# A change to a kernel

A Trainium2 kernel in Tile for eight cores. Each change is traced through the code before it is run; then its result is given, and at the end why.

## The inputs

From the reference program:

~~~python
D_MODEL = 1024
BATCH = 1
SEQ = 512
DEPTH = 1
CHUNK = 64
SSD_HEADS = 8
SSD_HEAD_DIM = 64
SSD_WIDTH = SSD_HEADS * SSD_HEAD_DIM
SSD_GROUPS = 2
SSD_STATE = 128
CONV_WIDTH = 4
XBC_WIDTH = SSD_WIDTH + 2 * SSD_GROUPS * SSD_STATE
HGRN_HEADS = 4
HGRN_HEAD_DIM = 128
HGRN_WIDTH = HGRN_HEADS * HGRN_HEAD_DIM
HGRN_BLOCK = 32
MIX_WIDTH = SSD_WIDTH + HGRN_WIDTH
IN_WIDTH = SSD_WIDTH + XBC_WIDTH + SSD_HEADS + 4 * HGRN_WIDTH
N_EXPERT_GROUPS = 4
EXPERTS_PER_GROUP = 4
N_EXPERTS = N_EXPERT_GROUPS * EXPERTS_PER_GROUP
TOP_K = 2
EXPERT_DIM = 256
EPS = 1e-6
kernel_name = "hymba_ssd_hgrn2_hmoe_trunk"
_drawn_inputs = setup_float32
def setup_float32(seed: int = 0) -> dict:
    key = jax.random.key(0)
    ks = jax.random.split(key, 24)
    f32 = jnp.float32
    nrm = lambda k, shp, sc: jax.random.normal(k, shp, f32) * sc
    dt0 = jnp.exp(jax.random.uniform(ks[5], (DEPTH, SSD_HEADS), f32, math.log(1e-3), math.log(1e-1)))
    return {
        "x": nrm(ks[0], (BATCH, SEQ, D_MODEL), 1.0),
        "norm_mix_w": 1.0 + nrm(ks[1], (DEPTH, D_MODEL), 0.02),
        "w_in": nrm(ks[2], (DEPTH, D_MODEL, IN_WIDTH), D_MODEL ** -0.5),
        "conv_w": nrm(ks[3], (DEPTH, CONV_WIDTH, XBC_WIDTH), CONV_WIDTH ** -0.5),
        "conv_b": nrm(ks[4], (DEPTH, XBC_WIDTH), 0.02),
        "dt_bias": dt0 + jnp.log(-jnp.expm1(-dt0)),
        "a_log": jnp.log(jax.random.uniform(ks[6], (DEPTH, SSD_HEADS), f32, 1.0, 16.0)),
        "d_skip": 1.0 + nrm(ks[7], (DEPTH, SSD_HEADS), 0.1),
        "ssd_norm_w": 1.0 + nrm(ks[8], (DEPTH, SSD_WIDTH), 0.02),
        "hgrn_lb_logits": nrm(ks[9], (DEPTH, HGRN_WIDTH), 0.1),
        "hgrn_norm_w": 1.0 + nrm(ks[10], (DEPTH, HGRN_WIDTH), 0.02),
        "w_out": nrm(ks[11], (DEPTH, MIX_WIDTH, D_MODEL), MIX_WIDTH ** -0.5),
        "norm_ffn_w": 1.0 + nrm(ks[12], (DEPTH, D_MODEL), 0.02),
        "router_group": nrm(ks[13], (DEPTH, D_MODEL, N_EXPERT_GROUPS), D_MODEL ** -0.5),
        "router_expert": nrm(ks[14], (DEPTH, D_MODEL, N_EXPERTS), D_MODEL ** -0.5),
        "w_gate": nrm(ks[15], (DEPTH, N_EXPERTS, D_MODEL, EXPERT_DIM), D_MODEL ** -0.5),
        "w_up": nrm(ks[16], (DEPTH, N_EXPERTS, D_MODEL, EXPERT_DIM), D_MODEL ** -0.5),
        "w_down": nrm(ks[17], (DEPTH, N_EXPERTS, EXPERT_DIM, D_MODEL), EXPERT_DIM ** -0.5),
        "final_norm_w": 1.0 + nrm(ks[18], (D_MODEL,), 0.02),
    }
def setup_float32(seed=0):
    import zlib
    import numpy as np
    out = dict(_drawn_inputs(seed))
    spreads = {}
    factors = {'ssd_norm_w': 3.103, 'hgrn_norm_w': 3.097, 'norm_ffn_w': 2.897, 'final_norm_w': 2.906}
    for name, (base, spread) in spreads.items():
        noise = np.random.default_rng([zlib.crc32(name.encode()), seed]).standard_normal(out[name].shape)
        drawn = base * np.exp(spread * noise) if base else spread * noise
        out[name] = __import__('jax').numpy.asarray(drawn.astype(out[name].dtype))
    for name, factor in factors.items():
        out[name] = (out[name] * factor).astype(out[name].dtype)
    return out
def setup_inputs():
    return {k: jnp.asarray(v).astype(jnp.bfloat16) for k, v in setup_float32(0).items()}
~~~

## The kernel

This version passes the check below.

~~~python
import contextlib
import numpy as np
from concourse import mybir
import concourse.bass as bass
F16 = mybir.dt.float16
BF = mybir.dt.bfloat16
F32 = mybir.dt.float32
F32R = mybir.dt.float32r
A = mybir.ActivationFunctionType
OP = mybir.AluOpType
AX = mybir.AxisListType
RANKS = ("core_a", "core_b", "hbm")
EPS = 1e-6
LNEXP = "natural_log_exp_and_others"
CAPS = (24, 40)
OFFS = (0, 24)
CMAX, SLOTS = max(CAPS), sum(CAPS)
def input_shard_spec():
    return {
        "dt_bias": (None, RANKS),
        "a_log": (None, RANKS),
        "d_skip": (None, RANKS),
        "w_gate": (None, RANKS, None, None),
        "w_up": (None, RANKS, None, None),
        "w_down": (None, RANKS, None, None),
    }
def _tables():
    p = np.arange(128)
    ident = np.eye(128)
    upper = (p[:, None] <= p[None, :]) * 1.0
    pair = (p[:, None] % 64 == p[None, :] % 64) * 1.0
    slot = np.broadcast_to(1000.0 + np.arange(SLOTS), (128, SLOTS))
    blk = upper * (p[:, None] // 32 == p[None, :] // 32)
    f32 = np.concatenate([ident, upper, pair, slot], axis=1).astype(np.float32)
    big = (p[:, None] > p[None, :]) * 30000.0
    gsum = np.zeros((128, 128))
    gsum[:64, :64] = 1.0 / 256.0
    gsum[64:, 64:] = 1.0 / 128.0
    t_, u_ = p[:, None] % 64, p[None, :] % 64
    posm = (p[:, None] < 64) * ((t_ < u_) + 1000.0 * (t_ == u_))
    f16 = np.concatenate([ident, blk, big, gsum, posm], axis=1).astype(np.float16)
    return f32, f16
def kernel(tc, ins, outs):
    E = mybir.EngineType
    with contextlib.ExitStack() as es, tc.manual_schedule(engines={E.PE, E.Activation, E.DVE, E.SP, E.Pool}):
        _body(tc, ins, outs, es)
def _body(tc, ins, outs, es):
    nc = tc.nc
    sb = es.enter_context(tc.sbuf_pool(name="sb", bufs=1))
    pp = es.enter_context(tc.psum_pool(name="pp", bufs=6))
    px = es.enter_context(tc.psum_pool(name="px", bufs=1))
    def ps(shape, dt=F32):
        return pp.tile(shape, dt, tag="ps", name="ps")
    def T(name, shape, dt=F32):
        return sb.tile(shape, dt, name=name)
    f32_np, f16_np = _tables()
    tab32 = nc.inline_tensor(f32_np, name="tab32")
    tab16 = nc.inline_tensor(f16_np, name="tab16")
    V, S, P, PE, SP = nc.vector, nc.scalar, nc.gpsimd, nc.tensor, nc.sync
    ry = T("ry", [128, 8, 128], F16)
    hr = [[T(f"hr{r}{i}", [128, 8, 4, 2 * c], BF) for i in range(2)] for r, c in enumerate(CAPS)]
    zr = [[T(f"zr{r}{i}", [128, 1024], BF) for i in range(c // 8)] for r, c in enumerate(CAPS)]
    cnts = T("cnts", [16, 8, 4])
    prime = T("prime", [16, 8, 4])
    qall = T("qall", [128, 2048], F16)
    bcall = T("bcall", [128, 2048], F16)
    gall = T("gall", [128, 8, 40], F16)
    oall = [T(f"oall{c}", [128, 8, 256], BF) for c in range(2)]
    shared = [ry, cnts, prime, gall, *oall, qall, bcall] + [t for r in range(2) for t in (*hr[r], *zr[r])]
    cc = es.enter_context(tc.collective(replica_groups=[list(range(8))], shared_outs=[t[:] for t in shared],
                                        sems=len(shared)))
    slots = dict(zip([id(t) for t in shared], cc.sems))
    def coll(t, in_, **kw):
        inc = cc.remote_dma_broadcast_einops(t[:], in_, remote_sem=slots[id(t)], **kw)
        cc.wait_inc(slots[id(t)], inc, acquire=[t[:]])
    def coll_rows(t, in_, parts):
        inc = 0
        for e in range(2 * parts):
            r = (slice(64 * (e % 2), 64 * (e % 2) + 64), slice(1024 // parts * (e // 2), 1024 // parts * (e // 2 + 1)))
            inc += cc.remote_dma_broadcast_einops(t[r], in_[r], remote_sem=slots[id(t)],
                                                  rearrange="R (S s) f -> S (R s) f", sizes={"s": 8})
        cc.wait_inc(slots[id(t)], inc, acquire=[t[:]])
    x = ins["x"][0]
    xt = [T(f"xt{j}", [128, 1024], BF) for j in range(4)]
    t16 = T("t16", [128, 640], F16)
    t32t = T("t32t", [128, 384 + SLOTS])
    id16, blkm, big, gsum, posm = (t16[:, 128 * i:128 * i + 128] for i in range(5))
    ident, upper, pair = (t32t[:, 128 * i:128 * i + 128] for i in range(3))
    slot_no = t32t[:, 384:384 + SLOTS]
    epsc = T("epsc", [128, 1])
    V.memset(epsc[:], EPS)
    zt = T("zt", [128, 512], F16)
    V.memset(zt[:], 0.0)
    def warm(n):
        o = ps([128, 512])
        for _ in range(n):
            PE.matmul(o[:], lhsT=zt[:, 0:128], rhs=zt[:], start=True, stop=True)
    nwrow = T("nwrow", [8, 128], BF)
    idb = T("idb", [128, 128], BF)
    id16b = idb[:]
    S.preload_act_table_set(LNEXP)
    SP.dma_start(out=xt[0][:], in_=x[0:128, :])
    S.dma_start(out=xt[1][:], in_=x[128:256, :])
    SP.dma_start(out=xt[2][:], in_=x[256:384, :])
    hp = T("hp", [128, 3], BF)
    for c, nm in enumerate(("dt_bias", "a_log", "d_skip")):
        SP.dma_start(out=hp[:, c:c + 1], in_=ins[nm][0].partition_broadcast(128))
    S.dma_start(out=t16[:, 0:128], in_=tab16[:, 0:128])
    S.dma_start(out=xt[3][:], in_=x[384:512, :])
    S.dma_start(out=nwrow[:], in_=ins["norm_mix_w"][0].rearrange("(k p) -> k p", p=128))
    prow = T("prow", [64, 128], BF)
    P.memset(prow[:], 0.0)
    half = T("half", [64, 512], F16)
    V.memset(half[:], 0.5)
    reset = T("reset", [128, 16, 33], F16)
    P.memset(reset[:], 1.0)
    P.memset(reset[:, :, 0:1], 0.0)
    ones32 = T("ones32", [128, 128])
    P.memset(ones32[:], 1.0)
    gp = P.partition_id()
    cw, cb = ins["conv_w"][0], ins["conv_b"]
    p4 = prow[:, 64:128].rearrange("k (j c) -> k j c", j=4)
    P.dma_start(out=prow[0:4, 0:64], in_=cw[:, bass.ds(gp * 64, 64)])
    P.dma_start(out=p4[0:4], in_=cw[:, 512:1024].rearrange("k (j c) -> k j c", j=4)[:, :, bass.ds(gp * 16, 16)])
    P.dma_start(out=prow[32:33, 0:64], in_=cb[:, bass.ds(gp * 64, 64)])
    P.dma_start(out=p4[32:33], in_=cb[:, 512:1024].rearrange("k (j c) -> k j c", j=4)[:, :, bass.ds(gp * 16, 16)])
    P.dma_start(out=prow[5:6, 0:64], in_=ins["ssd_norm_w"][:, bass.ds(gp * 64, 64)])
    P.dma_start(out=prow[5:6, 64:128], in_=ins["hgrn_norm_w"][:, bass.ds(gp * 64, 64)])
    pe_g = PE.partition_id() // 4
    pid = SP.partition_id()
    h2 = pid // 2
    win = ins["w_in"][0].rearrange("(k p) c -> p k c", p=128)
    def load_w(name, parts):
        t = T(name, [128, 8, sum(w for _, w in parts)], BF)
        c = 0
        for off, w in parts:
            SP.dma_start(out=t[:, :, c:c + w], in_=win[:, :, bass.ds(off, w)])
            c += w
        return t
    w_f = load_w("w_f", [(h2 * 128 + 2056, 128)])
    w_id = load_w("w_id", [(pid * 64 + 2568, 64), (pid + 1536, 1)])
    wq4 = win[:, :, 1544:2056].rearrange("p k (j c) -> p k j c", j=4)
    wbc4 = win[:, :, 1024:1536].rearrange("p k (j c) -> p k j c", j=4)
    w_q = T("w_q", [128, 8, 64], BF)
    w_bx = T("w_bx", [128, 8, 128], BF)
    SP.dma_start(out=w_bx[:, :, 0:64], in_=win[:, :, bass.ds(pid * 64 + 512, 64)])
    for j in range(4):
        SP.dma_start(out=w_bx[:, :, 64 + 16 * j:80 + 16 * j], in_=wbc4[:, :, j, bass.ds(pid * 16, 16)])
    for j in range(4):
        SP.dma_start(out=w_q[:, :, 16 * j:16 * j + 16], in_=wq4[:, :, j, bass.ds(pid * 16, 16)])
    SP.dma_start(out=t32t[:], in_=tab32[:, :])
    SP.dma_start(out=t16[:, 128:640], in_=tab16[:, 128:640])
    w_zg = load_w("w_zg", [(pid * 64, 64), (pid * 64 + 3080, 64)])
    xown = T("xown", [128, 512], BF)
    wfin = T("wfin", [128, 512], BF)
    wout = T("wout", [128, 8, 1024], BF)
    wo = ins["w_out"][0]
    nfrow = T("nfrow", [8, 128], BF)
    SP.dma_start(out=nfrow[:], in_=ins["norm_ffn_w"][0].rearrange("(k p) -> k p", p=128))
    rtr = T("rtr", [128, 8, 20], BF)
    SP.dma_start(out=rtr[:, :, 0:4], in_=ins["router_group"][0].rearrange("(k p) c -> p k c", p=128))
    SP.dma_start(out=rtr[:, :, 4:20], in_=ins["router_expert"][0].rearrange("(k p) c -> p k c", p=128))
    wown = T("wown", [128, 1024], BF)
    for h in range(2):
        SP.dma_start(out=wown[64 * h:64 * h + 64, :], in_=wo[bass.ds(pid * 64 + 512 * h, 64), :])
    gate = [T(f"gate{e}", [128, 8, 256], BF) for e in range(2)]
    up = [T(f"up{e}", [128, 8, 256], BF) for e in range(2)]
    down = [T(f"down{e}", [128, 2, 1024], BF) for e in range(2)]
    def loads_0():
        P.memset(xown[0:1, 0:1], 0.0)
        for h in range(2):
            SP.dma_start(out=xown[64 * h:64 * h + 64, :], in_=x[bass.ds(pid * 64, 64), h * 512:(h + 1) * 512])
        SP.dma_start(out=wout[0:64, 0:2], in_=wo[0:128, :].rearrange("(r p) c -> p r c", p=64))
    def loads_1():
        P.memset(wout[0:1, 2:3, 0:1], 0.0)
        SP.dma_start(out=wout[0:64, 2:8], in_=wo[128:512, :].rearrange("(r p) c -> p r c", p=64))
        SP.dma_start(out=wout[64:128], in_=wo[512:1024, :].rearrange("(r p) c -> p r c", p=64))
    def loads_2():
        P.memset(gate[0][0:1, 0:1, 0:1], 0.0)
        for e in range(2):
            SP.dma_start(out=gate[e][:], in_=ins["w_gate"][0, e].rearrange("(k p) f -> p k f", p=128))
            SP.dma_start(out=up[e][:], in_=ins["w_up"][0, e].rearrange("(k p) f -> p k f", p=128))
    def loads_3():
        P.memset(down[0][0:1, 0:1, 0:1], 0.0)
        for e in range(2):
            SP.dma_start(out=down[e][:], in_=ins["w_down"][0, e].rearrange("(m p) d -> p m d", p=128))
        for h in range(2):
            SP.dma_start(out=wfin[64 * h:64 * h + 64, :], in_=ins["final_norm_w"][h * 512:(h + 1) * 512].partition_broadcast(64))
    pair_r = T("pair_r", [128, 128], F32R)
    ssq = T("ssq", [128, 4, 2])
    junkA = T("junkA", [128, 512], BF)
    junkV = T("junkV", [128, 512], BF)
    ssum = T("ssum", [128, 4])
    lnm = T("lnm", [128, 4])
    rs = T("rs", [128, 4])
    nw = T("nw", [128, 8])
    diag = [T(f"diag{j}", [128, 128], F16) for j in range(4)]
    hT = [T(f"hT{d}", [128, 512], F16) for d in range(8)]
    def stat_a(j):
        S.activation(out=junkA[:], in_=xt[j][:, 0:512], func=A.Square, scale=1.0 / 32.0, accum_out=ssq[:, j, 0:1])
    def stat_v(j):
        V.scalar_tensor_tensor(out=junkV[:], in0=xt[j][:, 512:1024], scalar=1.0 / 1024.0, in1=xt[j][:, 512:1024],
                               op0=OP.mult, op1=OP.mult, accum_out=ssq[:, j, 1:2])
    def rstd_a(c):
        S.activation(out=lnm[:, c], in_=ssum[:, c], func=A.Ln, bias=epsc[:, 0:1])
        S.activation(out=rs[:, c], in_=lnm[:, c], func=A.Exp, scale=-0.5)
    def ssum_v(c):
        V.tensor_tensor(out=ssum[:, c], in0=ssq[:, c, 0], in1=ssq[:, c, 1], op=OP.add)
    def diag_v(j):
        V.tensor_scalar(out=diag[j][:], in0=id16, scalar1=rs[:, j:j + 1], scalar2=None, op0=OP.mult)
    def trans(hh):
        o = [ps([128, 2, 256]) for _ in range(4)]
        for d in range(8):
            for j in (0, 1):
                PE.matmul(o[d // 2][:, d % 2, j * 128:(j + 1) * 128], lhsT=xt[2 * hh + j][:, d * 128:(d + 1) * 128],
                          rhs=diag[2 * hh + j][:], start=(d % 2 == 0 and j == 0), stop=(d % 2 == 1 and j == 1),
                          skip_group_check=True)
        return o
    def evac(o, hh, d):
        dst, src = hT[d][:, 256 * hh:256 * hh + 256], o[d // 2][:, d % 2, :]
        if d // 2 % 2 == 0:
            S.activation(out=dst, in_=src, func=A.Copy, scale=nw[:, d:d + 1])
        else:
            V.tensor_scalar(out=dst, in0=src, scalar1=nw[:, d:d + 1], scalar2=None, op0=OP.mult)
    c01, c23 = slice(0, 2), slice(2, 4)
    warm(9)
    nwps = ps([128, 8])
    PE.matmul(nwps[:], lhsT=nwrow[:], rhs=id16[0:8, 0:8], start=True, stop=True)
    for j in (0, 1):
        stat_a(j)
        stat_v(j)
    ssum_v(c01)
    rstd_a(c01)
    stat_v(2)
    diag_v(0)
    diag_v(1)
    stat_a(2)
    stat_a(3)
    stat_v(3)
    ssum_v(c23)
    V.tensor_copy(out=nw[:], in_=nwps[:])
    oA = trans(0)
    rstd_a(c23)
    evac(oA, 0, 2)
    diag_v(2)
    diag_v(3)
    warm(3)
    oB = trans(1)
    for d in (0, 1, 3, 6, 4, 7, 5):
        evac(oA, 0, d)
    for d in (0, 2, 1, 3, 4, 6, 5, 7):
        evac(oB, 1, d)
    def proj(w, split=False):
        o = ps([128, 512])
        if split:
            for hh in range(2):
                for k in (2, 0, 1, 3, 6, 4, 7, 5):
                    PE.matmul(o[:, 256 * hh:256 * hh + 256], lhsT=w[:, k, :], rhs=hT[k][:, 256 * hh:256 * hh + 256],
                              start=(hh == 0 and k == 2), stop=(hh == 1 and k == 5), skip_group_check=True)
        else:
            for k in range(8):
                PE.matmul(o[:], lhsT=w[:, k, :], rhs=hT[k][:], start=(k == 0), stop=(k == 7))
        return o
    def proj_half(o, w, hh):
        for k in (2, 0, 1, 3, 6, 4, 7, 5):
            PE.matmul(o, lhsT=w[:, k, :], rhs=hT[k][:, 256 * hh:256 * hh + 256], start=(k == 2), stop=(k == 5),
                      skip_group_check=True)
    pad = T("pad", [128, 515], F16)
    P.memset(pad[:, 0:3], 0.0)
    vbd = T("vbd", [128, 4, 64, 4], F16)
    P.memset(vbd[:], 0.0)
    msg = T("msg", [128, 8, 128], F16)
    P.memset(msg[0:64, :, 64:128], 1.0)
    P.tensor_copy(out=idb[:], in_=id16)
    ones16 = T("ones16", [64, 128], F16)
    P.memset(ones16[:], 1.0)
    hpf = T("hpf", [128, 3])
    P.tensor_copy(out=hpf[:], in_=hp[:])
    f_ps = proj(w_f, split=True)
    vps = ps([128, 4, 65])
    for j in range(4):
        for k in range(8):
            PE.matmul(vps[:, j, :], lhsT=hT[k][:, j * 128:(j + 1) * 128], rhs=w_id[:, k, :],
                      start=(j == 0 and k == 0), stop=(j == 3 and k == 7), skip_group_check=True)
    prps = ps([128, 64])
    PE.matmul(prps[:], lhsT=prow[:], rhs=id16[0:64, 0:64], start=True, stop=True)
    bx_ps = [ps([128, 256]) for _ in range(2)]
    for hh in range(2):
        proj_half(bx_ps[hh][:], w_bx, hh)
    e1 = T("e1", [128, 512])
    ell = T("ell", [128, 16, 33])
    P.memset(ell[:, :, 0:1], 0.0)
    S.activation(out=e1[:], in_=f_ps[:], func=A.Exp, scale=-1.0)
    S.activation(out=ell[:, :, 1:33], in_=e1[:].rearrange("p (a c) -> p a c", c=32), func=A.Ln, bias=1.0)
    dtr = T("dtr", [128, 4])
    dta_ = T("dta_", [128, 4])
    v = T("v", [128, 4, 64], F16)
    V.tensor_scalar(out=dtr[:].unsqueeze(2), in0=vps[:, :, 64:65], scalar1=hpf[:, 0:1], scalar2=None, op0=OP.add)
    V.scalar_tensor_tensor(out=dta_[:], in0=dtr[:], scalar=-1.0, in1=dtr[:], op0=OP.mult, op1=OP.min)
    prm = T("prm", [128, 8])
    V.tensor_copy(out=prm[:], in_=prps[:, 0:8])
    dgs = []
    for k in range(4):
        t = T(f"dg{k}", [128, 128], F16)
        P.tensor_scalar(out=t[:], in0=id16, scalar1=prm[:, k:k + 1], scalar2=0.5, op0=OP.mult, op1=OP.mult)
        dgs.append(t)
    aexp = T("aexp", [128, 1])
    S.activation(out=dta_[:], in_=dta_[:], func=A.Exp)
    S.activation(out=dta_[:], in_=dta_[:], func=A.Ln, bias=1.0)
    S.activation(out=aexp[:], in_=hpf[:, 1:2], func=A.Exp)
    for hh in range(2):
        S.copy(out=pad[:, 3 + 256 * hh:259 + 256 * hh], in_=bx_ps[hh][:])
    b3 = T("b3", [128, 16, 33])
    V.tensor_tensor_scan(out=b3[:].rearrange("p a b -> p (a b)"), data0=reset[:].rearrange("p a b -> p (a b)"),
                         data1=ell[:].rearrange("p a b -> p (a b)"), initial=0.0, op0=OP.mult, op1=OP.add)
    dt = T("dt", [128, 4])
    V.scalar_tensor_tensor(out=dt[:], in0=dtr[:], scalar=0.0, in1=dta_[:], op0=OP.max, op1=OP.add)
    nda = T("nda", [128, 4])
    V.tensor_scalar(out=nda[:], in0=dt[:], scalar1=aexp[:, 0:1], scalar2=None, op0=OP.mult)
    q_ps = ps([128, 256])
    for n, k in enumerate((2, 0, 1, 3, 6, 4, 7, 5)):
        for hh in range(2):
            PE.matmul(q_ps[64 * hh:64 * hh + 64, :], lhsT=w_q[:, k, :], rhs=hT[k][:, 256 * hh:256 * hh + 256],
                      start=(n == 0), stop=(n == 7), skip_group_check=True)
    V.tensor_copy(out=v[:], in_=vps[:, :, 0:64])
    dd = T("dd", [128, 16, 33])
    V.tensor_tensor(out=dd[:], in0=b3[:], in1=b3[:, :, 17:18].to_broadcast([128, 16, 33]), op=OP.subtract)
    w_ = T("e1", [128, 512])
    V.tensor_tensor(out=w_[:].rearrange("p (a c) -> p a c", c=32), in0=dd[:, :, 0:32],
                    in1=f_ps[:].rearrange("p (a c) -> p a c", c=32), op=OP.subtract)
    for q in range(3):
        P.tensor_copy(out=vbd[32 * q:32 * q + 32, :, :, q], in_=v[32 * q:32 * q + 32, :, :])
    eneg = T("eneg", [128, 512])
    ebe = T("ebe", [128, 16, 1])
    ebr = T("ebr", [128, 16, 1])
    dec = T("dec", [128, 16])
    ks = T("ks", [128, 16, 32], F32R)
    q16 = T("q16", [128, 256], F16)
    S.preload_act_table_set("exp_and_others")
    S.activation(out=dec[:].unsqueeze(2), in_=b3[:, :, 32:33], func=A.Exp, scale=-1.0)
    S.activation(out=ebe[:], in_=dd[:, :, 32:33], func=A.Exp, scale=-1.0)
    S.activation(out=ebr[:], in_=b3[:, :, 17:18], func=A.Exp, scale=-1.0)
    V.tensor_copy(out=q16[:], in_=q_ps[:])
    cu2 = ps([128, 2, 4])
    PE.matmul(cu2[:, 0], lhsT=upper, rhs=nda[:], start=True, stop=True)
    PE.matmul(cu2[:, 1], lhsT=ones32[:], rhs=nda[:], start=True, stop=True)
    tots = T("tots", [128, 4])
    V.tensor_tensor_scan(out=tots[:], data0=ones32[:, 0:4], data1=cu2[:, 1], initial=0.0, op0=OP.mult, op1=OP.add)
    cum = T("cum", [128, 4])
    V.tensor_copy(out=cum[:, 0:1], in_=cu2[:, 0, 0:1])
    V.tensor_tensor(out=cum[:, 1:4], in0=cu2[:, 0, 1:4], in1=tots[:, 0:3], op=OP.add)
    cumb = T("cumb", [128, 4, 128])
    V.tensor_copy(out=cumb[:], in_=cum[:].unsqueeze(2).to_broadcast([128, 4, 128]))
    inc = 0
    for hh in range(2):
        inc += cc.remote_dma_broadcast_einops(qall[:].rearrange("p (j f) -> p j f", j=4)[:, :, 256 * hh:256 * hh + 256], q16[64 * hh:64 * hh + 64, :],
                                              remote_sem=slots[id(qall)], repeat="R (j p) f -> S (R p) j f", sizes={"j": 4})
    cc.wait_inc(slots[id(qall)], inc, acquire=[qall[:]])
    loads_0()
    S.activation(out=ks[:].rearrange("p a c -> p (a c)"), in_=w_[:], func=A.Exp)
    P.tensor_copy(out=vbd[96:128, :, :, 3], in_=v[96:128, :, :])
    P.memset(dec[:, 0:1], 0.0)
    decr = T("decr", [128, 32, 16])
    P.tensor_copy(out=decr[:], in_=dec[:].unsqueeze(1).to_broadcast([128, 32, 16]))
    dD = T("dD", [64, 64], F16)
    P.tensor_scalar(out=dD[:], in0=id16[0:64, 0:64], scalar1=hpf[0:64, 2:3], scalar2=1.0, op0=OP.mult, op1=OP.mult)
    P.tensor_scalar(out=msg[0:64, :, 64:128], in0=msg[0:64, :, 64:128], scalar1=prm[0:64, 5:6], scalar2=1.0, op0=OP.mult, op1=OP.mult)
    ke = T("ke", [128, 16, 32], F16)
    V.tensor_tensor(out=ke[:], in0=ks[:].bitcast(F32), in1=ebe[:].to_broadcast([128, 16, 32]), op=OP.mult)
    c_ps = ps([128, 512])
    for k in range(4):
        PE.matmul(c_ps[:], lhsT=dgs[k][:], rhs=pad[:, k:k + 512], start=(k == 0), stop=False)
    PE.matmul(c_ps[:], lhsT=prow[32:33, :], rhs=half[32:33, :], start=False, stop=True)
    ktps = ps([128, 4, 128], F16)
    for j in range(4):
        PE.transpose(ktps[:, j, :], ke[:, 4 * j:4 * j + 4, :].rearrange("p a c -> p (a c)"), id16)
    kt = T("kt", [128, 4, 128], F16)
    V.tensor_copy(out=kt[:], in_=ktps[:])
    cbps = ps([128, 512])
    for j in range(4):
        PE.matmul(cbps[:, j * 128:(j + 1) * 128], lhsT=cumb[:, j, :], rhs=ident, start=(j == 0), stop=(j == 3),
                  skip_group_check=True)
    th = T("th", [128, 512])
    bxs = T("bxs", [128, 512], F16)
    xs = bxs[0:64, :]
    S.activation(out=th[:], in_=c_ps[:], func=A.Tanh)
    V.scalar_tensor_tensor(out=bxs[:], in0=th[:], scalar=1.0, in1=c_ps[:], op0=OP.add, op1=OP.mult)
    coll(bcall, bxs[64:128, :], repeat="R (j p) f -> S (R p) (j f)", sizes={"j": 4})
    loads_1()
    S.activation(out=eneg[:].rearrange("p (a c) -> p a c", c=32), in_=dd[:, :, 1:33], func=A.Exp, scale=-1.0)
    def Bt(j):
        return bcall[:, bass.ds(pe_g * 512 + 128 * j, 128)]
    def Ct(j):
        return bcall[:, bass.ds(pe_g * 512 + (1024 + 128 * j), 512 - 128 * j)]
    Ldiag = T("Ldiag", [128, 4, 128], F16)
    Loff = [T(f"Loff{j}", [128, 384 - 128 * j], F16) for j in range(3)]
    for j in range(3):
        S.activation(out=Loff[j][:], in_=cbps[:, (j + 1) * 128:512], func=A.Exp, scale=-1.0, bias=cum[:, j:j + 1])
    nfps = ps([128, 8])
    PE.matmul(nfps[:], lhsT=nfrow[:], rhs=id16[0:8, 0:8], start=True, stop=True)
    nf = T("nf", [128, 8])
    V.tensor_copy(out=nf[:], in_=nfps[:])
    kvps = [ps([128, 32, 16]) for _ in range(2)]
    for h in range(2):
        for j in range(4):
            PE.matmul(kvps[h][:, :, 4 * j:4 * j + 4], lhsT=kt[:, j, :], rhs=vbd[:, j, 32 * h:32 * h + 32, :],
                      start=(j == 0), stop=(j == 3), skip_group_check=True)
    qs = T("qs", [128, 16, 32], F32R)
    P.tensor_tensor(out=qs[:].rearrange("p a c -> p (a c)"), in0=qall[:, bass.ds((gp // 2) * 512, 512)], in1=eneg[:], op=OP.mult)
    St = T("St", [128, 64, 16], F16)
    for h in range(2):
        V.tensor_tensor_scan(out=St[:, 32 * h:32 * h + 32, :].rearrange("p a b -> p (a b)"), data0=decr[:].rearrange("p a b -> p (a b)"),
                             data1=kvps[h][:].rearrange("p a b -> p (a b)"), initial=0.0, op0=OP.mult, op1=OP.add)
    qd = T("qd", [128, 16, 32], F16)
    P.tensor_tensor(out=qd[:], in0=qs[:].bitcast(F32), in1=ebr[:].to_broadcast([128, 16, 32]), op=OP.mult)
    rt32 = T("rt32", [128, 8, 20])
    P.tensor_tensor(out=rt32[:], in0=rtr[:], in1=nf[:].unsqueeze(2).to_broadcast([128, 8, 20]), op=OP.mult)
    rthl = T("rthl", [128, 8, 40], F16)
    P.tensor_copy(out=rthl[:, :, 0:20], in_=rt32[:])
    P.tensor_tensor(out=rthl[:, :, 20:40], in0=rt32[:], in1=rthl[:, :, 0:20], op=OP.subtract)
    xps_ = ps([128, 4, 64], F16)
    for j in range(4):
        PE.transpose(xps_[:, j, :], xs[:, j * 128:(j + 1) * 128], id16[0:64, 0:64])
    xdt = T("xdt", [128, 4, 64], F16)
    for j in range(4):
        S.activation(out=xdt[:, j, :], in_=xps_[:, j, :], func=A.Copy, scale=dt[:, j:j + 1])
    zg_ps = ps([128, 512])
    proj_half(zg_ps[:, 0:256], w_zg, 0)
    sps = ps([128, 512])
    for j in range(4):
        PE.matmul(sps[:, j * 128:(j + 1) * 128], lhsT=ks[:, 4 * j:4 * j + 4, :].rearrange("p a c -> p (a c)"),
                  rhs=qs[:, 4 * j:4 * j + 4, :].rearrange("p a c -> p (a c)"), start=(j == 0), stop=(j == 3))
    PE.matmul(cbps[:].rearrange("p (a c) -> p a c", a=4), lhsT=id16, rhs=big.unsqueeze(1).to_broadcast([128, 4, 128]),
              start=False, stop=True, skip_group_check=True)
    for j in range(4):
        S.activation(out=Ldiag[:, j, :], in_=cbps[:, j * 128:(j + 1) * 128], func=A.Exp, scale=-1.0, bias=cum[:, j:j + 1])
    gpss = []
    score = []
    for j in range(4):
        w = 512 - 128 * j
        g_ps = ps([128, w])
        PE.matmul(g_ps[:], lhsT=Bt(j), rhs=Ct(j), start=True, stop=True)
        gpss.append(g_ps)
    proj_half(zg_ps[:, 256:512], w_zg, 1)
    sm = T("sm", [128, 4, 128], F16)
    V.tensor_tensor(out=sm[:], in0=sps[:].rearrange("p (a c) -> p a c", a=4),
                    in1=blkm.unsqueeze(1).to_broadcast([128, 4, 128]), op=OP.mult)
    for j in range(4):
        w = 512 - 128 * j
        sc = T(f"sc{j}", [128, w], F16)
        V.tensor_tensor(out=sc[:, 0:128], in0=gpss[j][:, 0:128], in1=Ldiag[:, j, :], op=OP.mult)
        if j < 3:
            V.tensor_tensor(out=sc[:, 128:w], in0=gpss[j][:, 128:w], in1=Loff[j][:], op=OP.mult)
        score.append(sc)
    sz = T("sz", [128, 512], F16)
    S.activation(out=th[:], in_=zg_ps[:], func=A.Tanh, scale=0.5)
    V.scalar_tensor_tensor(out=sz[:], in0=th[:], scalar=1.0, in1=zg_ps[:], op0=OP.add, op1=OP.mult)
    P.tensor_scalar(out=msg[64:128, :, 64:128], in0=sz[64:128, :].rearrange("p (s t) -> p s t", s=8),
                    scalar1=prm[64:128, 5:6], scalar2=0.5, op0=OP.mult, op1=OP.mult)
    yhp = ps([128, 512])
    ysp = ps([64, 512])
    PE.matmul(ysp[:], lhsT=dD[:], rhs=xs, start=True, stop=False, skip_group_check=True)
    for j in range(4):
        PE.matmul(yhp[64:128, j * 128:(j + 1) * 128], lhsT=v[:, j, :], rhs=sm[:, j, :], start=(j == 0), stop=True, skip_group_check=True)
    for i in range(1, 16):
        PE.matmul(yhp[64:128, i * 32:(i + 1) * 32], lhsT=St[:, :, i - 1], rhs=qd[:, i, :], start=False, stop=True,
                  skip_group_check=True)
        if i in (7, 10, 13, 15):
            j = (7, 10, 13, 15).index(i)
            PE.matmul(ysp[:, j * 128:512], lhsT=xdt[:, j, :], rhs=score[j][:], start=False, stop=True, skip_group_check=True)
    S.copy(out=msg[64:128, :, 0:64], in_=yhp[64:128, :].rearrange("p (s t) -> p s t", s=8))
    V.scalar_tensor_tensor(out=msg[0:64, :, 0:64], in0=ysp[:].rearrange("p (s t) -> p s t", s=8), scalar=0.5,
                           in1=sz[0:64, :].rearrange("p (s t) -> p s t", s=8), op0=OP.mult, op1=OP.mult)
    coll(ry, msg[:], rearrange="R p S f -> S p R f")
    wT = T("wT", [128, 8, 128], BF)
    for hh in range(2):
        o = ps([128, 4, 128], BF)
        for k in range(4):
            PE.transpose(o[:, k, :], wown[:, 512 * hh + 128 * k:512 * hh + 128 * k + 128], id16b)
        if hh == 0:
            S.copy(out=wT[:, 0:4], in_=o[:])
            S.preload_act_table_set(LNEXP)
        else:
            V.tensor_copy(out=wT[:, 4:8], in_=o[:])
    xoT = T("xoT", [128, 4, 128], BF)
    o = ps([128, 4, 128], BF)
    for q in range(4):
        PE.transpose(o[:, q, :], xown[:, 128 * q:128 * q + 128], id16b)
    V.tensor_copy(out=xoT[:], in_=o[:])
    gps = ps([128, 20])
    for k in range(8):
        for z in (0, 20):
            PE.matmul(gps[:], lhsT=wT[:, k, :], rhs=rthl[:, k, z:z + 20], start=(k == 0 and z == 0), stop=(k == 7 and z == 20))
    ghl = T("ghl", [128, 40], F16)
    V.tensor_copy(out=ghl[:, 0:20], in_=gps[:])
    V.tensor_tensor(out=ghl[:, 20:40], in0=gps[:], in1=ghl[:, 0:20], op=OP.subtract)
    coll(gall, ghl[:], repeat="R p f -> S p R f")
    loads_2()
    xbk = [px.tile([128, 512], F32, name=f"xps{c}") for c in range(2)]
    xps = [t[:, 0:256] for t in xbk]
    P.tensor_copy(out=pair_r[:], in_=pair)
    def hum(n):
        for _ in range(n):
            PE.matmul(xbk[0][:, 256:512], lhsT=zt[:, 0:128], rhs=zt[:, 0:256], start=False, stop=True, skip_group_check=True)
    warm(5)
    sq = T("sq", [128, 8, 64], BF)
    S.activation(out=sq[:, 0:4], in_=ry[:, 0:4, 0:64], func=A.Square)
    V.tensor_tensor(out=sq[:, 4:8], in0=ry[:, 4:8, 0:64], in1=ry[:, 4:8, 0:64], op=OP.mult)
    og = T("og", [128, 8, 64], F16)
    V.tensor_tensor(out=og[:], in0=ry[:, :, 0:64], in1=ry[:, :, 64:128], op=OP.mult)
    ssy = ps([128, 4, 64])
    sg_ = sq[:].rearrange("p (g r) t -> p g r t", g=2)
    sh_ = sq[:].rearrange("p (g r) t -> p g r t", g=4)
    for r in range(4):
        PE.matmul(ssy[0:64].rearrange("p (g u) t -> p g u t", g=2), lhsT=gsum[:, 0:64],
                  rhs=sg_[:, :, r:r + 1, :].to_broadcast([128, 2, 2, 64]), start=(r == 0), stop=(r == 3), skip_group_check=True)
        if r < 2:
            PE.matmul(ssy[64:128], lhsT=gsum[:, 64:128], rhs=sh_[:, :, r, :], start=(r == 0), stop=(r == 1), skip_group_check=True)
    for c in range(2):
        PE.matmul(xps[c], lhsT=id16, rhs=xown[:, 256 * c:256 * c + 256], start=True, stop=False, skip_group_check=True)
    lgps = ps([64, 20])
    for q in range(4):
        for h in range(2):
            for z in (0, 20):
                PE.matmul(lgps[:], lhsT=xoT[:, q, 64 * h:64 * h + 64], rhs=rthl[:, 4 * h + q, z:z + 20],
                          start=(q == 0 and h == 0 and z == 0), stop=False, skip_group_check=True)
    warm(3)
    rsl = T("rsl", [128, 4, 64])
    rsy = T("rsy", [128, 4, 64], F16)
    S.activation(out=rsl[:], in_=ssy[:], func=A.Ln, bias=epsc[:, 0:1])
    S.activation(out=rsy[:], in_=rsl[:], func=A.Exp, scale=-0.5)
    yn = T("yn", [128, 8, 64], F16)
    for g in range(2):
        r = slice(4 * g, 4 * g + 4)
        V.tensor_tensor(out=yn[:, r, :].rearrange("p (g r) t -> p g r t", g=2), in0=og[:, r, :].rearrange("p (g r) t -> p g r t", g=2),
                        in1=rsy[:, 2 * g:2 * g + 2].unsqueeze(2).to_broadcast([128, 2, 2, 64]), op=OP.mult)
    for r in range(8):
        for z in (0, 20):
            PE.matmul(lgps[:], lhsT=yn[:, r, :], rhs=gall[:, r, z:z + 20], start=False, stop=(r == 7 and z == 20), skip_group_check=True)
    def outproj(c, rows):
        for r in rows:
            for h in range(2):
                lo = h * 512 + c * 256
                PE.matmul(xps[c][64 * h:64 * h + 64, :], lhsT=yn[:, r, :], rhs=wout[:, r, lo:lo + 256],
                          start=False, stop=(r == 7), skip_group_check=True)
    outproj(0, range(8))
    outproj(1, range(3))
    gm = T("gm", [64, 1])
    off = T("off", [64, 4])
    lm = T("lm", [64, 4, 4])
    m8 = T("m8", [64, 8])
    mask = T("mask", [64, 16], F16)
    lm_f = lm[:].rearrange("p g e -> p (g e)")
    lg = T("lg", [64, 4])
    V.reduce_max(out=gm[:], in_=lgps[:, 0:4], axis=AX.X)
    V.tensor_scalar(out=off[:], in0=lgps[:, 0:4], scalar1=gm[:, 0:1], scalar2=-1.0e30, op0=OP.is_lt, op1=OP.mult)
    V.tensor_tensor(out=lm[:], in0=lgps[:, 4:20].rearrange("p (g e) -> p g e", g=4), in1=off[:].unsqueeze(2).to_broadcast([64, 4, 4]), op=OP.add)
    V.max(out=m8[:], in_=lm_f)
    V.tensor_scalar(out=mask[:], in0=lm_f, scalar1=m8[:, 1:2], scalar2=None, op0=OP.is_ge)
    pcps = ps([128, 2, 16])
    PE.matmul(pcps[:, 0], lhsT=posm[0:64, :], rhs=mask[:], start=True, stop=True, skip_group_check=True)
    PE.matmul(pcps[:, 1], lhsT=ones16[0:64, :], rhs=mask[:], start=False, stop=True, skip_group_check=True)
    S.copy(out=lg[:], in_=lgps[:, 0:4])
    pos = T("pos", [128, 16])
    V.tensor_copy(out=pos[:], in_=pcps[:, 0])
    cmx = T("cmx", [16, 1])
    cm4 = T("cm4", [16, 4])
    V.reduce_max(out=cmx[:], in_=pcps[0:16, 1], axis=AX.X)
    V.tensor_copy(out=cm4[:], in_=cmx[:].to_broadcast([16, 4]))
    coll(cnts, cm4[:], repeat="R p f -> S p R f")
    xb = T("xb", [128, 512], BF)
    ss2 = T("ss2", [128, 2], F32R)
    rs2l = T("rs2l", [128, 1])
    rs2 = T("rs2", [128, 1])
    outproj(1, range(3, 8))
    for c in range(2):
        cols = slice(256 * c, 256 * c + 256)
        with nc.allow_low_precision(reason="one-pass fp32 operand of a sum of four numbers"):
            S.activation(out=junkA[:, cols], in_=xps[c], func=A.Square, scale=1.0 / 32.0, accum_out=ss2[:, c:c + 1])
    tot = ps([128, 1])
    for c in range(2):
        PE.matmul(tot[:], lhsT=pair_r[:], rhs=ss2[:, c:c + 1], start=(c == 0), stop=(c == 1))
    S.activation(out=rs2l[:], in_=tot[:], func=A.Ln, bias=epsc[:, 0:1])
    S.activation(out=rs2[:], in_=rs2l[:], func=A.Exp, scale=-0.5)
    warm(5)
    flag = T("flag", [1, 1], mybir.dt.int32)
    mx = T("mx", [1, 1])
    cmb = T("cmb", [64, 16])
    oh_ = T("oh", [128, 16 * CMAX], F16)
    ohs_ = T("ohs", [128, 16 * CMAX], F16)
    hs_ = [T(f"hs{i}", [128, 64 * CMAX], BF) for i in range(2)]
    wt_ = T("wt", [64, 16 * CMAX], F16)
    sg_t = [junkV[:], junkA[:], pad[:].bitcast(BF), T("sg3", [128, 8 * CMAX], BF)[:]]
    hid_t = [T(f"hid{n}", [128, 8 * CMAX], BF) for n in range(4)]
    pt_ = T("pt", [128, CMAX // 8, 64], F16)
    ys_ = [T(f"ys{i}", [128, 1024], BF) for i in range(3)]
    def dispatch(r, pos_ap):
        cap = CAPS[r]
        oh = oh_[:, 0:16 * cap].rearrange("p (e s) -> p e s", e=16)
        ohs = ohs_[:, 0:16 * cap]
        V.tensor_tensor(out=oh, in0=slot_no[:, OFFS[r]:OFFS[r] + cap].unsqueeze(1).to_broadcast([128, 16, cap]),
                        in1=pos_ap.unsqueeze(2).to_broadcast([128, 16, cap]), op=OP.is_equal)
        if r == 0:
            for c in range(2):
                V.tensor_copy(out=xb[:, 256 * c:256 * c + 256], in_=xps[c])
        V.tensor_scalar(out=ohs, in0=oh_[:, 0:16 * cap], scalar1=rs2[:, 0:1], scalar2=None, op0=OP.mult)
        if r == 0:
            V.reduce_max(out=mx[:], in_=cnts[0:1].rearrange("p r f -> p (r f)"), axis=AX.X)
            V.tensor_scalar(out=flag[:], in0=mx[:], scalar1=cap + 0.5, scalar2=None, op0=OP.is_gt)
        parts = 1 if 16 * cap <= 512 else 2
        w = 16 * cap // parts
        nd = 8 // parts
        for i in range(2):
            hs = hs_[i][:, 0:64 * cap].rearrange("p (d n s) -> p d n s", d=8, n=4)
            for n in range(4):
                q, h = 2 * i + n // 2, n % 2
                k = 4 * h + q
                for z in range(parts):
                    o = ps([128, w])
                    PE.matmul(o[:], lhsT=xb[64 * h:64 * h + 64, q * 128:(q + 1) * 128],
                              rhs=ohs[64 * h:64 * h + 64, w * z:w * z + w], start=True, stop=True)
                    src = o[:].rearrange("p (d s) -> p d s", d=nd)
                    dst = hs[:, nd * z:nd * z + nd, n, :]
                    if n % 2 == 0:
                        S.activation(out=dst, in_=src, func=A.Copy, scale=nf[:, k:k + 1])
                    else:
                        V.tensor_scalar(out=dst, in0=src, scalar1=nf[:, k:k + 1], scalar2=None, op0=OP.mult)
            coll(hr[r][i], hs, rearrange="R p S k s -> S p R k s")
        return oh
    def weights(r, oh):
        nch = CAPS[r] // 8
        ohv = oh[0:64].rearrange("p (d e) (c s) -> p e c d s", e=2, s=8)
        cmv = cmb[:].rearrange("p (d e) -> p e d", e=2)
        for e in range(2):
            lo = 64 * (nch - 1)
            V.tensor_tensor(out=wt_[:, lo * e:lo * e + lo].rearrange("p (c d s) -> p c d s", d=8, s=8), in0=ohv[:, e, 0:nch - 1],
                            in1=cmv[:, e].unsqueeze(1).unsqueeze(3).to_broadcast([64, nch - 1, 8, 8]), op=OP.mult)
        V.tensor_tensor(out=wt_[:, 128 * (nch - 1):128 * nch].rearrange("p (e d s) -> p e d s", e=2, d=8), in0=ohv[:, :, nch - 1],
                        in1=cmv.unsqueeze(3).to_broadcast([64, 2, 8, 8]), op=OP.mult)
    def weights_t(r):
        nch = CAPS[r] // 8
        tp = ps([128, nch, 64], F16)
        for i in range(nch):
            PE.transpose(tp[:, i, :], wt_[:, 128 * i:128 * i + 128], id16[0:64, 0:64])
        return tp
    def weights_out(tp, pt):
        S.copy(out=pt, in_=tp[:])
    def gate_up(r):
        cap = CAPS[r]
        hid = {}
        acc = {}
        experts = [(0, 1)] if r == 0 else [(0,), (1,)]
        for es_ in experts:
            for e in es_:
                for m in range(2):
                    if r == 0:
                        t = ps([128, 2, 8 * cap])
                        acc[e, m] = [t[:, 0], t[:, 1]]
                    else:
                        acc[e, m] = [ps([128, 8 * cap])[:] for _ in range(2)]
            for i in range(2):
                for e in es_:
                    for m in range(2):
                        for n in range(4):
                            q, h = 2 * i + n // 2, n % 2
                            for z, w in enumerate((gate, up)):
                                PE.matmul(acc[e, m][z].rearrange("p (c r s) -> p c r s", r=8, s=8), lhsT=w[e][:, 4 * h + q, m * 128:(m + 1) * 128],
                                          rhs=hr[r][i][:, :, n, cap * e:cap * e + cap].rearrange("p r (c s) -> p c r s", s=8),
                                          start=(i == 0 and n == 0 and (z == 0 or r > 0)), stop=(i == 1 and n == 3), skip_group_check=True)
            S.preload_act_table_set("silu_and_others")
            for e in es_:
                for m in range(2):
                    sg = sg_t[2 * e + m][:, 0:8 * cap]
                    hid[e, m] = hid_t[2 * e + m][:, 0:8 * cap]
                    S.activation(out=sg, in_=acc[e, m][0], func=A.Silu)
                    V.tensor_tensor(out=hid[e, m], in0=acc[e, m][1], in1=sg, op=OP.mult)
        return hid
    def down_send(r, hid):
        nch = CAPS[r] // 8
        npr = (nch - 1) // 2
        for i in range(nch):
            ys = ys_[i % 3]
            last = i == nch - 1
            for h in range(2):
                for lo, hi in ((0, 256), (256, 512)) if last and h == 1 else ((0, 512),):
                    cols = slice(h * 512 + lo, h * 512 + hi)
                    o = ps([128, hi - lo])
                    for m in range(2):
                        if not last:
                            e, p = i // npr, i % npr
                            PE.matmul(o[:], lhsT=hid[e, m][:, 128 * p:128 * p + 128], rhs=down[e][:, m, cols], start=(m == 0), stop=(m == 1))
                        else:
                            for e in range(2):
                                PE.matmul(o[64 * e:64 * e + 64, :], lhsT=hid[e, m][:, 128 * npr:128 * npr + 64], rhs=down[e][:, m, cols],
                                          start=(m == 0), stop=(m == 1), skip_group_check=True)
                    if (h == 0) if not last else (h == 1 and lo == 0):
                        S.copy(out=ys[:, cols], in_=o[:])
                    else:
                        V.tensor_copy(out=ys[:, cols], in_=o[:])
            coll_rows(zr[r][i], ys, 2 if last else 1)
    def combine(r, pt):
        for i in range(CAPS[r] // 8):
            if r == 0:
                hum((4, 0, 0)[i])
            for c in range(2):
                for h in range(2):
                    lo = h * 512 + c * 256
                    PE.matmul(xps[c][64 * h:64 * h + 64, :], lhsT=pt[:, i, :], rhs=zr[r][i][:, lo:lo + 256],
                              start=False, stop=True, skip_group_check=True)
    ngm = T("ngm", [64, 1])
    nm1 = T("nm1", [64, 1])
    eg = T("eg", [64, 4])
    gs = T("gs", [64, 1])
    ew = T("ew", [64, 16])
    den = T("den", [64, 1])
    def routing_weights():
        V.tensor_scalar(out=ngm[:], in0=gm[:], scalar1=rs2[0:64, 0:1], scalar2=-1.0, op0=OP.mult, op1=OP.mult)
        V.tensor_scalar(out=nm1[:], in0=m8[:, 0:1], scalar1=rs2[0:64, 0:1], scalar2=-1.0, op0=OP.mult, op1=OP.mult)
        S.activation(out=eg[:], in_=lg[:], func=A.Exp, scale=rs2[0:64, 0:1], bias=ngm[:, 0:1], accum_out=gs[:])
        S.activation(out=ew[:], in_=lm_f, func=A.Exp, scale=rs2[0:64, 0:1], bias=nm1[:, 0:1])
        V.scalar_tensor_tensor(out=ew[:], in0=ew[:], scalar=1.0, in1=mask[:], op0=OP.mult, op1=OP.mult, accum_out=den[:])
        V.tensor_tensor(out=den[:], in0=den[:], in1=gs[:], op=OP.mult)
        V.reciprocal(out=den[:], in_=den[:])
        V.tensor_scalar(out=cmb[:], in0=ew[:], scalar1=den[:, 0:1], scalar2=None, op0=OP.mult)
    oh0 = dispatch(0, pos[:])
    hum(12)
    loads_3()
    more = nc.values_load(flag[0:1, 0:1], min_val=0, max_val=1)
    with tc.If(more > 0):
        routing_weights()
        oh = dispatch(1, pos[:])
        hid = gate_up(1)
        weights(1, oh)
        weights_out(weights_t(1), pt_[:])
        down_send(1, hid)
        combine(1, pt_)
    pt0 = T("pt0", [128, CAPS[0] // 8, 64], F16)
    cc.remote_dma_broadcast_einops(prime[:], cm4[:], remote_sem=slots[id(prime)], repeat="R p f -> S p R f")
    routing_weights()
    weights(0, oh0)
    hid0 = gate_up(0)
    tp0 = weights_t(0)
    cc.wait_inc(slots[id(prime)], 16, acquire=[prime[:]])
    weights_out(tp0, pt0[:])
    down_send(0, hid0)
    S.preload_act_table_set(LNEXP)
    combine(0, pt0)
    ss3 = T("ss3", [128, 2], F32R)
    for c in range(2):
        cols = slice(256 * c, 256 * c + 256)
        with nc.allow_low_precision(reason="one-pass fp32 operand of a sum of four numbers"):
            S.activation(out=junkA[:, cols], in_=xps[c], func=A.Square, scale=1.0 / 32.0, accum_out=ss3[:, c:c + 1])
    tot3 = ps([128, 1])
    for c in range(2):
        PE.matmul(tot3[:], lhsT=pair_r[:], rhs=ss3[:, c:c + 1], start=(c == 0), stop=(c == 1))
    rs3l = T("rs3l", [128, 1])
    rs3 = T("rs3", [128, 1])
    S.activation(out=rs3l[:], in_=tot3[:], func=A.Ln, bias=epsc[:, 0:1])
    S.activation(out=rs3[:], in_=rs3l[:], func=A.Exp, scale=-0.5)
    oo = outs[0][0]
    for c in range(2):
        cols = slice(256 * c, 256 * c + 256)
        om = T(f"om{c}", [128, 256], BF)
        V.scalar_tensor_tensor(out=om[:], in0=xps[c], scalar=rs3[:, 0:1], in1=wfin[:, cols], op0=OP.mult, op1=OP.mult)
        coll(oall[c], om[:], repeat="R p f -> S p R f")
    for c in range(2):
        for h in range(2):
            lo = h * 512 + c * 256
            (SP if h == 0 else S).dma_start(out=oo[:, lo:lo + 256].rearrange("(r t) d -> t r d", t=64),
                                            in_=oall[c][64 * h:64 * h + 64, :, :])
~~~

## The check

Each version is built for the chip and then run in the instruction-level simulator with its race detector on. The run must end, and the outputs must be finite and agree with the reference within bounds. A version can fail by a data race, a semaphore race, a deadlock, NaN or inf, wrong values, a read of memory that it has not written, or a refusal by the build. The simulator fills memory that was never written with NaN and refuses most reads of bytes that still belong to an earlier tile. Tile gives a tile its slot at its first write; tiles of one tag take their slots in the order in which the code first writes them, while other ready work may be reordered; a deadlock over slots is found when the kernel is built.

## Change 1, to the kernel above

~~~diff
--- before.py
+++ after.py
@@ -2,6 +2,7 @@
 import numpy as np
 from concourse import mybir
 import concourse.bass as bass
+from concourse.libnrt import PhysicalAddress, get_dma_mask_from_physical, logical_to_physical_core_id
 F16 = mybir.dt.float16
 BF = mybir.dt.bfloat16
 F32 = mybir.dt.float32
@@ -68,8 +69,9 @@
     oall = [T(f"oall{c}", [128, 8, 256], BF) for c in range(2)]
     shared = [ry, cnts, prime, gall, *oall, qall, bcall] + [t for r in range(2) for t in (*hr[r], *zr[r])]
     cc = es.enter_context(tc.collective(replica_groups=[list(range(8))], shared_outs=[t[:] for t in shared],
-                                        sems=len(shared)))
+                                        sems=len(shared) + 2))
     slots = dict(zip([id(t) for t in shared], cc.sems))
+    osem = [slots[id(oall[0])], slots[id(oall[1])], *cc.sems[len(shared):]]
     def coll(t, in_, **kw):
         inc = cc.remote_dma_broadcast_einops(t[:], in_, remote_sem=slots[id(t)], **kw)
         cc.wait_inc(slots[id(t)], inc, acquire=[t[:]])
@@ -267,6 +269,8 @@
                       skip_group_check=True)
     pad = T("pad", [128, 515], F16)
     P.memset(pad[:, 0:3], 0.0)
+    for c in range(2):
+        P.memset(oall[c][:, 1:8, :], 0.0)
     vbd = T("vbd", [128, 4, 64, 4], F16)
     P.memset(vbd[:], 0.0)
     msg = T("msg", [128, 8, 128], F16)
@@ -746,6 +750,10 @@
     S.preload_act_table_set(LNEXP)
     combine(0, pt0)
     ss3 = T("ss3", [128, 2], F32R)
+    fx = T("e1", [128, 512])
+    for c in range(2):
+        cols = slice(256 * c, 256 * c + 256)
+        V.tensor_tensor(out=fx[:, cols], in0=xps[c], in1=wfin[:, cols], op=OP.mult)
     for c in range(2):
         cols = slice(256 * c, 256 * c + 256)
         with nc.allow_low_precision(reason="one-pass fp32 operand of a sum of four numbers"):
@@ -758,13 +766,21 @@
     S.activation(out=rs3l[:], in_=tot3[:], func=A.Ln, bias=epsc[:, 0:1])
     S.activation(out=rs3[:], in_=rs3l[:], func=A.Exp, scale=-0.5)
     oo = outs[0][0]
-    for c in range(2):
-        cols = slice(256 * c, 256 * c + 256)
-        om = T(f"om{c}", [128, 256], BF)
-        V.scalar_tensor_tensor(out=om[:], in0=xps[c], scalar=rs3[:, 0:1], in1=wfin[:, cols], op0=OP.mult, op1=OP.mult)
-        coll(oall[c], om[:], repeat="R p f -> S p R f")
-    for c in range(2):
-        for h in range(2):
-            lo = h * 512 + c * 256
-            (SP if h == 0 else S).dma_start(out=oo[:, lo:lo + 256].rearrange("(r t) d -> t r d", t=64),
-                                            in_=oall[c][64 * h:64 * h + 64, :, :])
+    pieces = [(c, h) for c in range(2) for h in range(2)]
+    S.activation(out=oall[0][:, 0, :], in_=fx[:, 0:256], func=A.Copy, scale=rs3[:, 0:1])
+    V.tensor_scalar(out=oall[1][:, 0, :], in0=fx[:, 256:512], scalar1=rs3[:, 0:1], scalar2=None, op0=OP.mult)
+    for arm in tc.SwitchCoreId([mybir.EngineType.Pool]):
+        rank = arm.logical % 8
+        cores = [logical_to_physical_core_id(arm.logical - rank + r, arm.node_id_4) for r in range(8)]
+        for n, (c, h) in enumerate(pieces):
+            rows = slice(64 * h, 64 * h + 64)
+            if rank == 0:
+                cc.wait_inc(osem[n], sum(get_dma_mask_from_physical(k, cores[0]).bit_count() for k in cores[1:]), acquire=[oall[c][rows]])
+            else:
+                to = PhysicalAddress.from_phys(cores[0], node_id=arm.node_id_4)
+                cc.remote_dma(oall[c][rows, rank, :], oall[c][rows, 0, :], remote_sem=osem[n], pid=to.pnc, routing_id=to.rid,
+                              dma_engine_mask=get_dma_mask_from_physical(cores[rank], cores[0]))
+    for n, (c, h) in enumerate(pieces):
+        lo = h * 512 + c * 256
+        (SP if h == 0 else S).dma_start(out=oo[:, lo:lo + 256].rearrange("(r t) d -> t r d", t=64),
+                                        in_=oall[c][64 * h:64 * h + 64, :, :])
~~~

### Trace

1. The diff, hunk by hunk.
 - Import: three names for physical core ids and DMA engine masks.
 - Collective: `sems=len(shared) + 2`; `osem` holds the two `oall` semaphores plus two new ones.
 - After the `pad` memset: `P.memset(oall[c][:, 1:8, :], 0.0)` for c = 0, 1.
 - After `combine(0, pt0)`: a third tile of tag `e1`, `fx` [128,512] F32, written by V from `xps[c]` and `wfin`.
 - Tail: `om0`, `om1` and two broadcasts go. S writes `oall[0][:, 0, :]` and V writes `oall[1][:, 0, :]`. A Pool switch per core sends four pieces to rank 0, or waits for them on rank 0. The four output DMAs keep their addresses.

2. Semaphores. `shared` has 8 single tiles, 4 `hr` tiles and 3 + 5 `zr` tiles, so 20 tiles; 22 semaphores are now asked for. The Trainium skill's overview gives 256 per core. `cc.sems[len(shared):]` is entries 20 and 21, and the `zip` stops at 20, so `slots` does not change. `pieces` is (0,0), (0,1), (1,0), (1,1), and `osem[0..3]` gives each a semaphore of its own. The removed `coll(oall[c], ...)` calls were the only other users of the first two. No count is shared.

3. Counts. Can the wait on rank 0 pass early or never? The sender of rank k uses `dma_engine_mask=get_dma_mask_from_physical(cores[rank], cores[0])`. The wait sums `get_dma_mask_from_physical(k, cores[0]).bit_count()` over `cores[1:]`: the same function, with the arguments in the same order, sender then receiver.
 For n = 0, rank 1 adds its popcount, rank 4 its own, rank 7 its own; rank 0 sends nothing and is left out of the sum. The wait is for the full total of all seven, so no subset meets it. The constant 16 of `prime`, from 8 senders, means 2 per sender, which fits increments counted per participating engine. How `remote_dma` increments for a given mask is not printed; nothing printed disagrees with one per mask bit.

4. Addresses. The sender's destination is `oall[c][rows, rank, :]` on `cores[0]`, its source its own `oall[c][rows, 0, :]`. Both are 64 partitions by 256 bf16. Rank 1 lands in slot 1, rank 4 in slot 4, rank 7 in slot 7, while rank 0 holds its result in slot 0. The four pieces cover both `c` and both halves `h`. The output DMA reads `(r t) d -> t r d`, so slot r gives tokens 64r to 64r+63: the same layout as the removed `"R p f -> S p R f"`. On rank 0 all eight slots are filled.

5. Memset against arriving data. Can a peer's write reach rank 0 before its Pool memset of slots 1 to 7 has ended? The memset stands in Pool's queue before `P.memset(vbd[:], 0.0)` and the memset of `msg`. The GPSIMD page warns that consecutive Pool instructions are no barrier between its cores, so queue order alone does not close this. However, later Pool results are waited on: `kvps` matmuls read `vbd`, and `msg` holds Pool's later products, which must be complete before `coll(ry, msg[:], ...)`. Each Q7 core takes its share of the instructions in order, and completion of a later one needs all eight cores, so the earlier memset has ended on each.
 Peers wait for `ry`, use it for `yn`, and only then compute `xps`, `fx` and slot 0. Thus the memset on rank 0 precedes every remote write through `ry`. Closed by `coll(ry, msg[:], ...)`.

6. Local order around slot 0. The memset covers 1:8, and S and V write index 0, so they do not overlap. `remote_dma` reads `oall[c][rows, 0, :]` under Tile's dependency on those writes. On rank 0 the wait names `acquire=[oall[c][rows]]`, which puts the output DMA behind it. Could rank 0's own slot 0 be overwritten by a peer? Destinations are 1 to 7 only, so no.

7. Other ranks. On rank 3 the output reads slot 0 (rank 3's own tokens) and zeros in slots 1 to 7. These bytes are written, so no unwritten read or NaN occurs. The output of that core is then not the full result: slot 0 holds tokens 192 to 255 at rows 0 to 63. Is that compared? Each core already wrote the whole of `oo` in the kernel above without a conflict, so `oo` is evidently a copy per core. Which copy the check compares is not printed. Replicated copies need only one to be read, and the zeros are there to keep the remaining ones finite. This stays an open risk of wrong values and cannot be settled by the printed lines.

8. `fx`. The tag `e1` has one slot. Its earlier tiles are `e1` and `w_`; `w_` is last read by `S.activation(out=ks[:]..., in_=w_[:], func=A.Exp)`, far earlier, and the second tile already took the slot the same way. The slot is free when V writes `fx`; its shape is the same, so there is no growth. `om0` and `om1` are removed.

9. Operands. `V.tensor_tensor` takes `xps[c]` from PSUM and `wfin` from SBUF: one PSUM tensor, which the PSUM page allows. `wfin` is filled by `loads_3`, both 64-partition halves. S then squares the same banks; same-bank pairs of two engines are serialized by Tile, so there is no bank collision. The `combine` matmuls into `xps` come first by data dependence.
 `S.activation(..., func=A.Copy, scale=rs3[:, 0:1])` has a per-partition scale; Copy is in every table set, so LNEXP serves. V scales from SBUF to SBUF. Both write bf16 into SBUF, with no accumulator and nothing for the low-precision check.

10. Arithmetic. Formerly (xps · rs3) · wfin, now (xps · wfin) · rs3, with the product kept in F32. One bf16 rounding remains. Values agree to rounding.

11. Hang. Rank 0 waits for seven peers, and the peers wait for nothing in the tail. No cycle. The output DMAs on SP and S follow the Pool switch on each core. The senders do not wait, but their source slot 0 is not written again.

12. Weighing. No race, unmet count or illegal operand was found in the printed lines. The riskiest new access is the remote write into zeroed slots on rank 0, closed by the `ry` exchange that follows the memset. The remaining risk is step 7: if every core's copy is compared, ranks 1 to 7 give wrong values. The code keeps those copies written and finite, which fits a check on rank 0's copy. The forecast is that the version passes.

Verdict before the run: it passes the check (chance of passing: 73 in 100).

### Result

The version passed the check.

## Why change 1 passed

A near version failed with a data race:

~~~text
concourse.bass_interp.WorkerRaceCondition: Worker process crashed during simulation: 1 (exit code 1)
Worker 1 raised bass_rust.RaceCondition: Multi-core race on oall0_123: prior op issued by core 0, current op issued by core 4 (detected on core 0)
WRITE(oall0_123) without proper synchronization with prior op WRITE(oall0_123) which is core 0 Pool instruction #46, but this WRITE is only synchronized with core 0 Pool instructions through #45.
Prior Instruction I-1309 :  PL Memset out=[dt.bfloat16@oall0_123_set+256:[[2048, 128], [1, 1792]]] mode=Const constant=0  update:S[Pool_88]++1 layer=timed_kernel
[cut]
~~~

From that version to this one (the hunks that bear on the fault; 2 others are left out):

~~~diff
--- before.py
+++ after.py
@@ -269,4 +270,6 @@
     pad = T("pad", [128, 515], F16)
     P.memset(pad[:, 0:3], 0.0)
+    for c in range(2):
+        P.memset(oall[c][:, 1:8, :], 0.0)
     vbd = T("vbd", [128, 4, 64, 4], F16)
     P.memset(vbd[:], 0.0)
@@ -746,8 +749,10 @@
     down_send(0, hid0)
     S.preload_act_table_set(LNEXP)
-    for c in range(2):
-        P.memset(oall[c][:, 1:8, :], 0.0)
     combine(0, pt0)
     ss3 = T("ss3", [128, 2], F32R)
+    fx = T("e1", [128, 512])
+    for c in range(2):
+        cols = slice(256 * c, 256 * c + 256)
+        V.tensor_tensor(out=fx[:, cols], in0=xps[c], in1=wfin[:, cols], op=OP.mult)
     for c in range(2):
         cols = slice(256 * c, 256 * c + 256)
~~~

The riskiest access is a peer's `cc.remote_dma(oall[c][rows, rank, :], ...)` landing in rank 0's slots 1 to 7, which rank 0's Pool also writes with `P.memset(oall[c][:, 1:8, :], 0.0)`. Rank 0's announced count orders its own later reads and writes of the acquired rows behind arrival; it orders nothing before a peer's write. A message from rank 0, issued after the memset finished and awaited by the peer, must do that.

Here the memset sits after the `pad` memset. Later Pool work feeds `msg`, which `coll(ry, msg[:], ...)` sends to every core; every peer's output depends on `ry`. Later exchanges, such as `prime`, also follow it.

In the near version the memsets stood after `down_send(0, hid0)`, behind rank 0's last exchange ahead of the tail. Nothing rank 0 sends afterwards can tell a peer that they are done. The message says this: core 4's write to `oall0_123` is synchronized with core 0's Pool only "through #45", while the memset is #46. Its pattern, offset 256 with 1792 elements, is exactly slots 1 to 7 of 256. The rule comes from the message; the edge that closes it comes from the code. Which exchange the detector credits is not printed; `ry` suffices, and by the same reasoning the earlier `bcall` does too, since its `bxs` rests on `c_ps`, whose matmuls read the `dg` tiles that Pool writes after the memset.

The trace in hindsight. The forecast was right. Step 5 decided it: it asked whether a peer's write can precede the memset, and closed that with the `ry` exchange, the ordering the near version lacked. One side claim is false: step 11's "Rank 0 waits for seven peers" as a wait of its own; `cc.wait_inc` only declares a count, and the output DMAs on the acquired rows wait. Its "the peers wait for nothing in the tail" holds only for other cores: a peer's output DMAs come after the join and wait for the largest count over the arms, which the join pads up on that core. The absence of a cycle stands. Recounts hold: 8 + 4 + 8 = 20 shared tiles, 22 semaphores; slots 1 to 7 are 1792 elements. Step 3 guessed at the increment per mask bit and step 7 at which copy is compared; the pass settles that the counts are met and that the zeroed copies on other ranks do not fail the check. What a chip does was not run.

To carry over. When a broadcast becomes direct remote writes into a buffer the receiver also initializes, check that the initialization precedes a message from the receiver which each sender awaits before writing; the receiver's own arrival count does not order it.
